# Completion waits for the small marker transfers on the sync queue of a DoRA matmul kernel

A Trainium2 kernel in Tile, reviewed for correctness before it was run.

## The reference

~~~python
import numpy as np
def setup_inputs():
    batch, seq_len, in_dim, out_dim = 16, 2048, 256, 256
    rank = 16
    return {
        "x": np.random.randn(batch, seq_len, in_dim).astype(np.float32),
        "W": np.random.randn(in_dim, out_dim).astype(np.float32) * 0.02,
        "lora_A": np.random.randn(in_dim, rank).astype(np.float32) * 0.02,
        "lora_B": np.random.randn(rank, out_dim).astype(np.float32) * 0.02,
        "m": np.abs(np.random.randn(out_dim).astype(np.float32)) + 0.1,
        "scale": np.float32(1.0),
    }
def reference(x: np.ndarray, W: np.ndarray, lora_A: np.ndarray, lora_B: np.ndarray,
              m: np.ndarray, scale: float) -> np.ndarray:
    batch, seq_len, in_dim = x.shape
    out_dim = W.shape[1]
    W_adapted = W + scale * (lora_A @ lora_B)
    W_norm = np.sqrt(np.sum(W_adapted ** 2, axis=0, keepdims=True) + 1e-8)
    W_normalized = W_adapted / W_norm
    W_final = W_normalized * m
    x_flat = x.reshape(-1, in_dim)
    y = x_flat @ W_final
    return y.reshape(batch, seq_len, out_dim).astype(np.float32)
import numpy as _np_drawn
_drawn = setup_inputs
def setup_inputs():
    _np_drawn.random.seed(185791344)
    return _drawn()
~~~

## The kernel before

This version passed the check below.

~~~python
from contextlib import ExitStack
import concourse.bass as bass
import concourse.tile as tile
from concourse import bass_utils, mybir
from concourse.masks import make_identity
from concourse._compat import with_exitstack
@with_exitstack
def kernel_body(
    ctx: ExitStack,
    tc: tile.TileContext,
    x: bass.AP,
    W: bass.AP,
    lora_A: bass.AP,
    lora_B: bass.AP,
    m: bass.AP,
    scale: float,
    out: bass.AP,
):
    nc = tc.nc
    P = 128
    FP32 = mybir.dt.float32
    BF16 = mybir.dt.bfloat16
    AF = mybir.ActivationFunctionType
    ALU = mybir.AluOpType
    x_flat = x.flatten_outer_dims()
    out_flat = out.flatten_outer_dims()
    N, IN = x_flat.shape
    OUT = W.shape[1]
    R = lora_A.shape[1]
    KC = IN // P
    J = 4
    DJ = 32
    BLK = DJ * P
    NBLK = N // BLK
    assert IN == OUT and IN % P == 0 and OUT % P == 0 and N % BLK == 0
    XBUFS = 5
    CH = DJ // J
    NCH = NBLK * CH
    NPR = NCH // 2
    PRB = CH // 2
    NXB = 2
    NXT = 2
    F8 = 2 * J * P
    PE = mybir.EngineType.PE
    critical = ExitStack()
    critical.enter_context(tc.tile_critical())
    def sb(name, shape, dtype):
        return ctx.enter_context(nc.sbuf_tensor(name, shape, dtype))
    def ps(name, shape, dtype):
        return ctx.enter_context(nc.psum_tensor(name, shape, dtype))
    x_bufs = [sb(f"x_sb{k}", [P, DJ, IN], FP32) for k in range(XBUFS)]
    xb_bufs = [sb(f"xb{k}", [P, 2 * J, IN], BF16) for k in range(NXB)]
    xt_bufs = [sb(f"xt{k}", [P, F8, KC], BF16) for k in range(NXT)]
    w_nat = sb("w_nat", [P, KC, OUT], FP32)
    a_nat = sb("a_nat", [P, KC, R], FP32)
    b_nat = sb("b_nat", [R, OUT], FP32)
    m_row = sb("m_row", [1, OUT], FP32)
    identity = sb("identity", [P, P], FP32)
    zeros = sb("zeros", [P, P], FP32)
    ones = sb("ones", [P, P], FP32)
    eps_col = sb("eps_col", [P, 1], FP32)
    warm = sb("warm", [P, 1], FP32)
    b_bf = sb("b_bf", [R, OUT], BF16)
    aT = sb("aT", [R, KC * P], BF16)
    wa = sb("wa", [P, KC, OUT], FP32)
    sq = sb("sq", [P, KC, OUT], FP32)
    wam = sb("wam", [P, KC, OUT], FP32)
    norm = sb("norm", [P, OUT], FP32)
    rnorm = sb("rnorm", [P, OUT], FP32)
    m_all = sb("m_all", [P, OUT], FP32)
    marks = sb("marks", [16, 32], FP32)
    w_final = sb("w_final", [P, KC, OUT], BF16)
    xt_ps = [ps(f"xt_ps{k}", [P, F8], FP32) for k in range(2)]
    y_ps = [ps(f"y_ps{k}", [P, J, OUT], FP32) for k in range(2)]
    aT_ps = y_ps[0][0:R, 0, :]
    ab_ps = y_ps[0][:, 2:4, :]
    n2_ps = y_ps[1][:, 0, :]
    mb_ps = y_ps[1][:, 2, :]
    late = [nc.alloc_semaphore(f"store{b}") for b in range(NBLK - XBUFS, NBLK + 1)]
    sems = {f"store{NBLK - XBUFS + k}": s for k, s in enumerate(late)}
    def sem(name):
        if name not in sems:
            sems[name] = tc.alloc_semaphore(name)
        return sems[name]
    parts = [(b * CH, CH) for b in range(NBLK - 1)]
    parts += [(NCH - CH, CH // 2), (NCH - CH // 2, CH // 2)]
    part_of = {}
    for n, (g0, cnt) in enumerate(parts):
        for g in range(g0, g0 + cnt):
            part_of[g] = n
    def in_sbuf(g0, cnt):
        b, c = divmod(g0, CH)
        return x_bufs[b % XBUFS][:, c * J : (c + cnt) * J, :]
    def in_dram(dram, g0, cnt):
        return dram[g0 * J * P : (g0 + cnt) * J * P].rearrange("(p j) k -> p j k", p=P)
    def load_x(n):
        nc.sync.dma_start(
            out=in_sbuf(*parts[n]), in_=in_dram(x_flat, *parts[n])
        ).then_inc(sem(f"load{n}"), 16)
    def store_y(n):
        nc.scalar.dma_start(
            out=in_dram(out_flat, *parts[n]), in_=in_sbuf(*parts[n])
        ).then_inc(sem(f"store{n}"), 16)
    nc.scalar.dma_start(
        out=a_nat[:], in_=lora_A.rearrange("(p t) r -> p t r", t=KC)
    ).then_inc(sem("load_a"), 16)
    nc.scalar.dma_start(
        out=w_nat[:], in_=W.rearrange("(p t) o -> p t o", t=KC)
    ).then_inc(sem("load_w"), 16)
    nc.scalar.dma_start(out=b_nat[:], in_=lora_B).then_inc(sem("load_b"), 16)
    nc.scalar.dma_start(out=m_row[:], in_=m[None, :]).then_inc(sem("load_m"), 16)
    for n in range(len(parts)):
        b = parts[n][0] // CH
        if b == XBUFS and parts[n][0] % CH == 0:
            for k in range(1, 17):
                nc.sync.dma_start(
                    out=marks[0:k, 0 : 16 + k], in_=lora_B[0:k, 0 : 16 + k]
                ).then_inc(sem("marks"), 16)
                nc.sync.wait_ge(sem("marks"), 16 * k)
        if b >= XBUFS and parts[n][0] % CH == 0:
            nc.sync.wait_ge(sem(f"store{b - XBUFS}"), 16)
        load_x(n)
    nc.gpsimd.memset(zeros[:], 0.0).then_inc(sem("pool"), 1)
    nc.gpsimd.wait_ge(sem("pool"), 1)
    nc.gpsimd.affine_select(
        out=identity[:],
        in_=zeros[:],
        compare_op=ALU.not_equal,
        fill=1.0,
        base=0,
        pattern=[[-1, P]],
        channel_multiplier=1,
    ).then_inc(sem("ident"), 1)
    for p in range(NPR):
        b, c = divmod(p, PRB)
        if p == 0 or part_of[2 * p - 1] != part_of[2 * p]:
            nc.gpsimd.wait_ge(sem(f"load{part_of[2 * p]}"), 16)
        if p >= NXB:
            nc.gpsimd.wait_ge(sem("turned"), p - NXB + 1)
        nc.gpsimd.tensor_copy(
            out=xb_bufs[p % NXB][:],
            in_=x_bufs[b % XBUFS][:, 2 * c * J : 2 * (c + 1) * J, :],
        ).then_inc(sem("rounded"), 1)
    nc.gpsimd.wait_ge(sem("turned"), NPR - NXB + 1)
    nc.gpsimd.memset(xb_bufs[NPR % NXB][:], 0.0).then_inc(sem("rounded"), 1)
    dv = sem("dve")
    nc.vector.memset(ones[:], 1.0)
    nc.vector.memset(eps_col[:], 1e-8).then_inc(dv, 1)
    nc.vector.wait_ge(sem("load_b"), 16)
    nc.vector.tensor_copy(out=b_bf[:], in_=b_nat[:])
    nc.vector.wait_ge(sem("pe"), 1)
    nc.vector.tensor_copy(out=aT[:], in_=aT_ps).then_inc(dv, 1)
    nc.vector.wait_ge(sem("load_w"), 16)
    nc.vector.wait_ge(sem("pe"), 2)
    nc.vector.scalar_tensor_tensor(
        out=wa[:], in0=ab_ps, scalar=float(scale), in1=w_nat[:], op0=ALU.mult, op1=ALU.add
    ).then_inc(dv, 1)
    nc.vector.wait_ge(dv, 3)
    nc.vector.tensor_mul(out=sq[:], in0=wa[:], in1=wa[:]).then_inc(dv, 1)
    nc.vector.wait_ge(sem("pe"), 4)
    nc.vector.tensor_copy(out=m_all[:], in_=mb_ps).then_inc(dv, 1)
    nc.vector.wait_ge(dv, 5)
    for t in range(KC):
        i = nc.vector.tensor_mul(out=wam[:, t], in0=wa[:, t], in1=m_all[:])
    i.then_inc(dv, 1)
    nc.vector.wait_ge(sem("act"), 1)
    nc.vector.reciprocal(out=rnorm[:], in_=norm[:]).then_inc(dv, 1)
    nc.vector.wait_ge(dv, 7)
    for t in range(KC):
        i = nc.vector.tensor_mul(out=w_final[:, t], in0=wam[:, t], in1=rnorm[:])
    i.then_inc(dv, 1)
    for p in range(NPR):
        nc.vector.wait_ge(sem("turned"), p + 1)
        nc.vector.tensor_copy(
            out=xt_bufs[p % NXT][:].rearrange("p r t -> p (r t)").bitcast(FP32),
            in_=xt_ps[p % 2][:],
        ).then_inc(sem("copied"), 1)
    nc.scalar.wait_ge(dv, 1)
    nc.scalar.activation(out=warm[:], in_=eps_col[:], func=AF.Sqrt)
    nc.scalar.wait_ge(sem("pe"), 3)
    nc.scalar.activation(
        out=norm[:], in_=n2_ps, func=AF.Sqrt, bias=eps_col[:]
    ).then_inc(sem("act"), 1)
    for g in range(NCH):
        b, c = divmod(g, CH)
        nc.scalar.wait_ge(sem("product"), g + 1)
        nc.scalar.copy(
            out=x_bufs[b % XBUFS][:, c * J : (c + 1) * J, :], in_=y_ps[g % 2][:]
        ).then_inc(sem("room"), 1)
        n = part_of[g]
        if g == NCH - 1 or part_of[g + 1] != n:
            nc.scalar.drain().then_inc(sem("done"), 1)
            nc.scalar.wait_ge(sem("done"), n + 1)
            store_y(n)
    pe = sem("pe")
    nc.tensor.wait_ge(sem("ident"), 1)
    nc.tensor.wait_ge(sem("load_a"), 16)
    for t in range(KC):
        i = nc.tensor.transpose(aT_ps[:, t * P : (t + 1) * P], a_nat[:, t, :], identity[:])
    i.then_inc(pe, 1)
    nc.tensor.wait_ge(dv, 2)
    for t in range(KC):
        i = nc.tensor.matmul(
            ab_ps[:, t, :], aT[:, t * P : (t + 1) * P], b_bf[:], start=True, stop=True
        )
    i.then_inc(pe, 1)
    nc.tensor.wait_ge(dv, 4)
    for t in range(KC):
        i = nc.tensor.matmul(
            n2_ps, ones[:], sq[:, t, :], start=(t == 0), stop=(t == KC - 1)
        )
    i.then_inc(pe, 1)
    nc.tensor.wait_ge(sem("load_m"), 16)
    nc.tensor.matmul(mb_ps, ones[0:1, :], m_row[:], start=True, stop=True).then_inc(pe, 1)
    nc.tensor.wait_ge(dv, 8)
    nc.tensor.sem_inc(sem("room"), 2)
    def take(name):
        nc.tensor.sem_inc(sem(name), -1).wait_op(sem(name), 1, "sem-ge")
    j_order = []
    for a in range(J // 2):
        j_order.append(a)
        j_order.append(a + J // 2)
    def turned(p):
        take("rounded")
        for j in range(2 * J):
            i = nc.tensor.transpose(
                xt_ps[p % 2][:, j * P : (j + 1) * P],
                xb_bufs[p % NXB][:, j, :].bitcast(FP32),
                identity[:],
            )
        i.then_inc(sem("turned"), 1)
    def product(p):
        take("copied")
        for h in range(2):
            take("room")
            for t in range(KC):
                for j in j_order:
                    r = (h * J + j) * P
                    i = nc.tensor.matmul(
                        y_ps[h][:, j, :],
                        xt_bufs[p % NXT][:, r : r + P, t],
                        w_final[:, t, :],
                        start=(t == 0 and (j % (J // 2)) == 0),
                        stop=(t == KC - 1 and (j % (J // 2)) == (J // 2) - 1),
                    )
            i.then_inc(sem("product"), 1)
    turned(0)
    with nc.Fori(0, NPR // 2, 1, engines=[PE], head_slot={PE: 128}):
        turned(1)
        product(0)
        product(1)
        turned(0)
    critical.close()
    tc.close()
    tc.compile()
    for s in late:
        nc.sync.wait_ge(s, 16)
        nc.sync.sem_clear(s)
_INS = ['x', 'W', 'lora_A', 'lora_B', 'm', 'scale']
_OUTS = [((16, 2048, 256), 'float32')]
_NUMBERS = {'scale': 1.0}
def kernel(**inputs):
    import numpy as _np
    import concourse.bacc as _bacc
    import concourse.tile as _tile
    from concourse import mybir as _mybir
    from concourse.bass_utils import run_bass_kernel_spmd as _run
    nc = _bacc.Bacc("TRN2", target_bir_lowering=False, num_devices=1)
    arrays, args = {}, []
    for name in _INS:
        if name in _NUMBERS:
            args.append(_NUMBERS[name])
            continue
        a = _np.ascontiguousarray(inputs[name])
        if a.dtype.kind in "iu":
            a = a.astype(_np.int64)
        arrays[f"in_{name}_dram"] = a
        args.append(nc.dram_tensor(f"in_{name}_dram", a.shape, _mybir.dt.from_np(a.dtype), kind="ExternalInput").ap())
    for i, (shape, dtype) in enumerate(_OUTS):
        dt = _mybir.dt.from_np(_np.dtype(dtype))
        args.append(nc.dram_tensor(f"out_{i}_dram", shape, dt, kind="ExternalOutput").ap())
    with _tile.TileContext(nc) as tc:
        kernel_body(tc, *args)
    r = _run(nc, [arrays], core_ids=[0])
    got = tuple(r.results[0][f"out_{i}_dram"] for i in range(len(_OUTS)))
    return got[0]
~~~

## The change

The kernel folds the LoRA product and the column normalisation into one bf16 weight, then streams x through five SBUF blocks: rounding, PE transpose, matmul, copy back in place, store. Before the sixth block is loaded, the sync queue issues sixteen small copies of growing shape from `lora_B` into `marks`. This version issues those copies back to back and collects their completion once, with a wait for 256 after the last load. The queue then no longer pays a full DMA round trip per marker before it goes on to the reloads.

~~~diff
--- before.py
+++ after.py
@@ -115,12 +115,12 @@
             for k in range(1, 17):
                 nc.sync.dma_start(
                     out=marks[0:k, 0 : 16 + k], in_=lora_B[0:k, 0 : 16 + k]
                 ).then_inc(sem("marks"), 16)
-                nc.sync.wait_ge(sem("marks"), 16 * k)
         if b >= XBUFS and parts[n][0] % CH == 0:
             nc.sync.wait_ge(sem(f"store{b - XBUFS}"), 16)
         load_x(n)
+    nc.sync.wait_ge(sem("marks"), 256)
     nc.gpsimd.memset(zeros[:], 0.0).then_inc(sem("pool"), 1)
     nc.gpsimd.wait_ge(sem("pool"), 1)
     nc.gpsimd.affine_select(
         out=identity[:],
~~~

## The check

The check is the build for the chip, then a run in the instruction-level simulator with its race detector on. The run must end, and the outputs must be finite and agree with the reference within bounds. The ways it can end:

A. it passes
B. a data race: two accesses to the same memory (SBUF, PSUM or DRAM) that nothing orders, a PSUM bank conflict among them
C. a semaphore race: a wait that different increments can meet, or an increment or clear that is not ordered with a wait and can change what the wait sees
D. deadlock or hang: instructions wait on each other for ever, whether the build finds the cycle, the simulator stops, or the run times out
E. NaN or inf turns up in an output or on the way
F. wrong values: finite, but they differ from the reference by more than the check allows
G. a read of memory that was never written or still holds another tile's data, or an access out of bounds
H. the build refuses the kernel: no space, an operand or instruction that the hardware rules do not allow, or a check of the builder such as low-precision accumulation
I. the chip stops the program with an error

## The review, before the run

**What changed.** Only the sync stream differs. `nc.sync.wait_ge(sem("marks"), 16 * k)` no longer follows each marker DMA. A single `nc.sync.wait_ge(sem("marks"), 256)` follows the load loop.

**Trip count.** N = 32768 and BLK = 4096, so NBLK = 8, CH = 8, and `parts` has 9 entries. The condition `b == XBUFS and parts[n][0] % CH == 0` holds only for n = 5, so the block runs once. It issues 16 DMAs of 16 increments each, 256 in all. The final wait needs every one of them, so it can be met and no subset of increments can meet it. The old code also reached 256, so the value is not new.

**Bounds.** The largest marker is `marks[0:16, 0:32]` from `lora_B[0:16, 0:32]`. The tensors are [16, 32] and [16, 256], both fp32. This is safe.

**The `marks` buffer (least trust).** Each marker writes `out=marks[0:k, 0 : 16 + k]`, and every region starts at partition 0, column 0.
- k = 1 writes row 0, columns 0–16.
- k = 2 writes rows 0–1, columns 0–17, so it rewrites all 17 words of k = 1.
- In general marker k+1 covers everything marker k wrote, so all 120 pairs overlap.

In the old version the wait for 16·k stood between marker k and marker k+1, so each write had landed before the next was issued. Now nothing stands between them. Sharing the sync queue does not help: the Trainium skill's page "DMA: Bandwidth & Descriptors" says that two DMAs on one queue start in order but are not ordered in their writes, and that the completion semaphore is the available ordering.

The shapes make this worse. By the same page's rule the slowest dimension sets how many DMA engines a copy uses, so these copies spread over differing sets of engines. The wait for 256 comes after all sixteen have been issued. It orders them against later sync work, not against each other. This is a write-after-write overlap on SBUF that no semaphore covers.

**Does the data matter?** Overlapping words receive the same `lora_B` values in any order, and no instruction reads `marks`. The output cannot change, so wrong values or NaN are unlikely. Only a detector that compares accesses would object, and the check runs with one on.

**Sources and other DMAs.** `lora_B` is only read, by the markers and by the `b_nat` load. The x loads and y stores touch other tensors.

**Did the removed waits order anything else?** Reloads of `x_bufs` still follow `nc.sync.wait_ge(sem(f"store{b - XBUFS}"), 16)`: blocks 5, 6 and 7 wait for stores 0, 1 and 2. Part 8 shares block 7's buffer, and that wait already precedes part 7. This is safe.

**Unchanged counts.**
- `rounded`: 32 + 1 increments against 33 takes.
- `copied`: 32 against 32.
- `room`: 2 + 64 against 64 takes.
- `turned`: 33 increments. The highest Pool wait is 31 and the highest Vector wait is 32.
- PE writes a transpose bank again only after `take("copied")` for its earlier contents.

**PSUM, numerics and layouts.** These are untouched, and the earlier version passed.

**Hang.** Marker DMAs wait on nothing, and their wait is the last in the load stream. No cycle is possible.

**Semaphore race.** Sixteen DMAs in flight share one semaphore, which would be unsafe for any intermediate threshold. The only remaining wait is for the total, so this is a minor suspicion.

**Remaining doubt.** A detector that treats one issuing queue as FIFO for writes would accept the overlap, and the kernel would then pass. The old one-wait-per-marker form suggests that the ordering was needed.

The repair is to restore the wait per marker, or to give each marker its own disjoint destination and keep the single wait for 256.

Chances: A 22%, B 69%, C 5%, D 1%, E 0%, F 1%, G 1%, H 1%, I 0%.

Forecast: B.

## The result

The version failed with a data race.

~~~text
RaceCondition: Single-core race (core 0)
WRITE(marks) without proper synchronization with prior op WRITE(marks) that updates marks to 16, but this WRITE only waited on marks >= 0. Both are SDMA packets (numbered per (queue, engine) ring, over the whole run, in the order their producers registered them): prior is packets on HWDGE queue of SP (qSPDynamicHW) engines 0 (#5 on engine 0); current is packets on HWDGE queue of SP (qSPDynamicHW) engines 0,1 (#6 on engine 0): same ring (engine 0), but no packet from #5 up to (not including) #6 carries DMB or WB, and a bit on the later packet itself orders nothing before it. Remedy: DMB or WB o [cut]
Prior Instruction I-66 :  SP DMACopy out=[dt.float32@marks_set:[[32, 1], [1, 17]]] in=[dt.float32@in_lora_B_dram_set:[[1, 1], [1, 17]]] queue=qSPDynamicHW mode=Copy oob_is_err=True cce_op=AluOpType.bypass single_packet=False ant_dge_precooked=True  update:S[marks]+=16
Current Instruction I-67 :  SP DMACopy out=[dt.float32@marks_set:[[32, 2], [1, 18]]] in=[dt.float32@in_lora_B_dram_set:[[256, 2], [1, 18]]] queue=qSPDynamicHW mode=Copy oob_is_err=True cce_op=AluOpType.bypass single_packet=False ant_dge_precooked=True  update:S[marks]+=16
~~~

## The repair

A later version passed the same check. Against the failing version:

~~~diff
--- before.py
+++ after.py
@@ -68,7 +68,7 @@
     norm = sb("norm", [P, OUT], FP32)
     rnorm = sb("rnorm", [P, OUT], FP32)
     m_all = sb("m_all", [P, OUT], FP32)
-    marks = sb("marks", [16, 32], FP32)
+    marks = sb("marks", [16, 17, 32], FP32)
     w_final = sb("w_final", [P, KC, OUT], BF16)
     xt_ps = [ps(f"xt_ps{k}", [P, F8], FP32) for k in range(2)]
     y_ps = [ps(f"y_ps{k}", [P, J, OUT], FP32) for k in range(2)]
@@ -114,7 +114,7 @@
         if b == XBUFS and parts[n][0] % CH == 0:
             for k in range(1, 17):
                 nc.sync.dma_start(
-                    out=marks[0:k, 0 : 16 + k], in_=lora_B[0:k, 0 : 16 + k]
+                    out=marks[0:k, k, 0 : 16 + k], in_=lora_B[0:k, 0 : 16 + k]
                 ).then_inc(sem("marks"), 16)
         if b >= XBUFS and parts[n][0] % CH == 0:
             nc.sync.wait_ge(sem(f"store{b - XBUFS}"), 16)
~~~

## Which parts matter

Each of these was run through the same check:

- only the part of the repair at lines 71 to 71 (from `marks = sb("marks", [16, 32], FP32)`) of the failing version: was refused by the build ("AssertionError: in_.size() = 17, out.size() = 544 in_.shape = (1, 17), out.shape = (1, 17, 32) /   line 283, in kernel: kernel_body(tc, *args) /   line 116, in kernel_body: nc.sync.dma_start(")
- only the part of the repair at lines 117 to 117 (from `out=marks[0:k, 0 : 16 + k], in_=lora_B[0:k, 0 : 16 + k]`) of the failing version: was refused by the build ("IndexError: too many indices for AP: access pattern is 2-dimensional, but 3 were indexed /   line 283, in kernel: kernel_body(tc, *args) /   line 117, in kernel_body: out=marks[0:k, k, 0 : 16 + k], in_=lora_B[0:k, 0 : 16 + k]")

## Why

**The fault.** Two lines make it together: the destination `out=marks[0:k, 0 : 16 + k]`, which always starts at partition 0 and column 0, and the removal of `nc.sync.wait_ge(sem("marks"), 16 * k)` from inside the loop.

**Order of events.** The marker block is entered once, at n = 5.
1. For k = 1 the sync engine issues a copy into `marks[0:1, 0:17]`. This is I-66 in the message, by its pattern `[[32, 1], [1, 17]]`. Its completion takes `marks` from 0 to 16.
2. For k = 2 it issues a copy into `marks[0:2, 0:18]`. This is I-67, with pattern `[[32, 2], [1, 18]]`. It rewrites all 17 words of partition 0 that I-66 writes.
3. Between the two, the failing version has no wait on `marks`. The tool says so: I-66 "updates marks to 16, but this WRITE only waited on marks >= 0". In the earlier version the wait for 16·1 = 16 stood here.

The tool also considers queue order. I-66 has packets on engine 0, and I-67 has packets on engines 0 and 1. Both use engine 0's ring on the same queue, but "no packet from #5 up to (not including) #6 carries DMB or WB". Sharing a ring is therefore not accepted as ordering two writes.

The added `nc.sync.wait_ge(sem("marks"), 256)` cannot help. It stands after all sixteen copies have been issued, so it orders what comes later on the sync engine and nothing among the copies.

**The repair.** `marks` becomes [16, 17, 32] and marker k writes `marks[0:k, k, 0 : 16 + k]`. In each partition, marker k now occupies words 32k to 32k + 15 + k, which ends at or before 32k + 31. No two markers touch the same word. Marker 16 ends at word 543, the last of the 17·32 = 544 words. Plane 0 is never written.

The cure is real: the overlapping accesses are gone, and nothing is hidden from the checker. The sixteen copies may still be in flight together, and the single wait for 256 is kept. That version passed, so the shared semaphore with one wait for its full total was acceptable to the check.

**Which lines count.** Both are needed. The new shape alone is refused because the old index then yields 544 elements against 17 (`in_.size() = 17, out.size() = 544`). The new index alone is refused because the tile has only two dimensions. Neither refusal says anything about the race. Each line merely needs the other to build, and the index line is the one that separates the destinations.

Restoring the wait for each marker is another cure. The earlier version contains it and passed. It brings back one completion round trip per marker.

**What is not settled.** The message names only the first pair. By the shapes, the other pairs overlap too, but no run reports them. The end of the remedy text is cut off.

## On a chip

On a chip the order in which the overlapping writes land would be undefined: the Trainium skill's page "DMA: Bandwidth & Descriptors" says that descriptors on one queue of one DMA engine start in order but may finish their writes out of order, and that nothing orders copies across the engines. The code shows no harm to the output, because every overlapping word receives the same `lora_B` value and nothing reads `marks`. In this kernel, then, the one objection on record is the checker's; no run on hardware is shown.

## The review in hindsight

The forecast was right, and the first pair it listed (k = 1 against k = 2) is the pair in the message. Two steps decided it: writing out the region of each marker, which showed that "marker k+1 covers everything marker k wrote", and refusing to count the sync queue as an ordering of writes. It also separated the harmless data from the race that a detector reports, which kept it from choosing wrong values or a pass.

Two supporting remarks carried less weight. "The shapes make this worse" was right that the sets of engines differ, as the message shows with engine 0 against engines 0 and 1, but it was not needed: the reported pair shares engine 0's ring, and the tool objects even there for want of a barrier on a packet. "The old one-wait-per-marker form suggests that the ordering was needed" is no evidence in itself; the overlap of the destinations is. The remaining doubt, a detector that takes one queue as FIFO for writes, is answered by the message: it does not.

## What to carry to other kernels

When waits inside a loop of DMAs are merged into one wait after the loop, write out the destination of each trip and look for overlap: the final wait orders later work, not the trips among themselves. One issuing queue, or even one ring, does not order two writes; a completion wait between them does, and disjoint destinations remove the need to order them against each other. A buffer that nobody reads, or that always gets the same values, is still checked for overlapping writes. If the waits are to go, check that each transfer has its own region, that every later use of the data waits for the full total, and that the removed waits ordered nothing else; the passing repair has separate regions and one wait for the full total.
